# A change to a kernel

A Trainium2 kernel in Tile for eight cores. Each change is traced through the code before it is run; then its result is given, and at the end why.

## The inputs

From the reference program:

~~~python
D_MODEL = 1024
BATCH = 1
SEQ = 128
DEPTH = 2
DEC_BATCH = 1
DEC_SEQ = 512
PAST_LEN = 256
GRID_W = 64
MIX_WIDTH = D_MODEL
ATT_WIDTH = MIX_WIDTH // 2
CONV_WIDTH = MIX_WIDTH - ATT_WIDTH
N_ATT_HEADS = 4
V_HEAD_DIM = ATT_WIDTH // N_ATT_HEADS
QK_HEAD_DIM = V_HEAD_DIM // 2
N_CONV_GROUPS = 8
CONV_K = 3
ROPE_BASE = 10000.0
D_FF = 2816
N_EXPERTS = 8
TOP_K = 2
D_FF_EXPERT = 1408
N_DENSE = (DEPTH + 1) // 2
N_MOE = DEPTH // 2
N_MOD = 6
Q_BLOCK = 128
NORM_EPS = 1e-6
IN_COLS = 3 * ATT_WIDTH + 3 * CONV_WIDTH
kernel_name = 'hybrid_diffattn_shortconv_prefix_dit_step'
_drawn_inputs = setup_float32
def setup_float32(seed: int = 0) -> dict:
    key = jax.random.key(0)
    ks = jax.random.split(key, 21)
    f32 = jnp.float32
    def nrm(k, shape, s):
        return jax.random.normal(k, shape, f32) * s
    return {
        'x_prompt': nrm(ks[0], (BATCH, SEQ, D_MODEL), 1.0),
        'x_sample': nrm(ks[1], (DEC_BATCH, DEC_SEQ, D_MODEL), 1.0),
        'cache_k': nrm(ks[2], (DEC_BATCH, DEPTH, PAST_LEN, N_ATT_HEADS, 2, QK_HEAD_DIM), 1.0),
        'cache_v': nrm(ks[3], (DEC_BATCH, DEPTH, PAST_LEN, N_ATT_HEADS, V_HEAD_DIM), 1.0),
        'c': nrm(ks[4], (DEC_BATCH, D_MODEL), 1.0),
        'c_ctx': nrm(ks[5], (D_MODEL,), 1.0),
        'w_ada': nrm(ks[6], (DEPTH, D_MODEL, N_MOD * D_MODEL), 0.5 * D_MODEL ** -0.5),
        'b_ada': nrm(ks[7], (DEPTH, N_MOD * D_MODEL), 0.01),
        'norm_mix_g': 1.0 + nrm(ks[8], (DEPTH, D_MODEL), 0.02),
        'norm_ffn_g': 1.0 + nrm(ks[9], (DEPTH, D_MODEL), 0.02),
        'w_in': nrm(ks[10], (DEPTH, D_MODEL, IN_COLS), D_MODEL ** -0.5),
        'lambda_qk': nrm(ks[11], (DEPTH, 4, QK_HEAD_DIM), 0.1),
        'subln_g': 1.0 + nrm(ks[12], (DEPTH, V_HEAD_DIM), 0.02),
        'conv_w': nrm(ks[13], (DEPTH, CONV_K, CONV_WIDTH), CONV_K ** -0.5),
        'w_out': nrm(ks[14], (DEPTH, MIX_WIDTH, D_MODEL), MIX_WIDTH ** -0.5),
        'w_gu_dense': nrm(ks[15], (N_DENSE, D_MODEL, 2 * D_FF), D_MODEL ** -0.5),
        'w_down_dense': nrm(ks[16], (N_DENSE, D_FF, D_MODEL), D_FF ** -0.5),
        'w_router': nrm(ks[17], (N_MOE, D_MODEL, N_EXPERTS), D_MODEL ** -0.5),
        'w_gu_moe': nrm(ks[18], (N_MOE, N_EXPERTS, D_MODEL, 2 * D_FF_EXPERT), D_MODEL ** -0.5),
        'w_down_moe': nrm(ks[19], (N_MOE, N_EXPERTS, D_FF_EXPERT, D_MODEL), D_FF_EXPERT ** -0.5),
        'final_g': 1.0 + nrm(ks[20], (D_MODEL,), 0.02),
    }
def setup_float32(seed=0):
    import zlib
    import numpy as np
    out = dict(_drawn_inputs(seed))
    spreads = {}
    factors = {'norm_mix_g': 2.804,
     'norm_ffn_g': 3.576,
     'subln_g': 24.885,
     'final_g': 8.812,
     'cache_k': 8.0,
     'cache_v': 8.0}
    for name, (base, spread) in spreads.items():
        noise = np.random.default_rng([zlib.crc32(name.encode()), seed]).standard_normal(out[name].shape)
        drawn = base * np.exp(spread * noise) if base else spread * noise
        out[name] = __import__('jax').numpy.asarray(drawn.astype(out[name].dtype))
    for name, factor in factors.items():
        out[name] = (out[name] * factor).astype(out[name].dtype)
    return out
def setup_inputs():
    return {k: jnp.asarray(v).astype(jnp.bfloat16) for k, v in setup_float32(0).items()}
~~~

## The kernel

This version passes the check below. Parts that the changes do not touch are left out, as marked.

~~~python
import math
import numpy as np
import concourse.bass as bass
import concourse.tile as tile
from concourse import mybir
from concourse.libnrt import PhysicalAddress
from concourse.replica_groups import get_dma_mask_from_physical, logical_to_physical_core_id
AF = mybir.ActivationFunctionType
ALU = mybir.AluOpType
AX = mybir.AxisListType
BF = mybir.dt.bfloat16
F16 = mybir.dt.float16
F32 = mybir.dt.float32
I32 = mybir.dt.int32
GROUPS = [list(range(8))]
ALL = ("core_a", "core_b", "hbm")
EPS = 1e-6
CAP = 32
REST = 48
def input_shard_spec():
    return {
        "x_prompt": (None, ALL, None),
        "x_sample": (None, ALL, None),
        "c": (None, ALL),
        "c_ctx": (ALL,),
        "w_ada": (None, ALL, None),
        "w_down_dense": (None, ALL, None),
        "w_gu_moe": (None, ALL, None, None),
        "w_down_moe": (None, ALL, None, None),
    }
def _consts():
    c16 = np.zeros((128, 1024), np.float16)
# ... lines 33 to 43 left out
    c16[:, 384:640] = np.tile(np.arange(1, 33), 8)[None, :]
    c16[:, 640:1024] = np.tile(np.arange(33, 81), 8)[None, :]
# ... lines 46 to 57 left out
def kernel(tc, ins, outs):
    from contextlib import ExitStack
    es = ExitStack()
    with es:
        es.enter_context(tc.manual_schedule())
        _body(tc, ins, outs, es, ExitStack)
def _body(tc, ins, outs, es, ExitStack):
    nc = tc.nc
    V, S, T = nc.vector, nc.scalar, nc.tensor
    y_p, y_s, new_k, new_v = outs
    c16_np, cs_np = _consts()
    c16_d = nc.inline_tensor(c16_np, name="c16")
    cs_d = nc.inline_tensor(cs_np, name="cs")
    arena = es.enter_context(tc.sbuf_pool(name="arena", bufs=1))
    st = es.enter_context(tc.sbuf_pool(name="st", bufs=1))
    wk = es.enter_context(tc.sbuf_pool(name="wk", bufs=2))
    early = ExitStack()
    wp = early.enter_context(tc.sbuf_pool(name="wp", bufs=1))
    mx = early.enter_context(tc.sbuf_pool(name="mx", bufs=1))
    big = es.enter_context(tc.psum_pool(name="big", bufs=2))
    sml = es.enter_context(tc.psum_pool(name="sml", bufs=4))
    def pair(dt=F32, n=1024):
        return big.tile([128, n], dt, name="pair", tag="pair")
    def sbank(dt=F32, n=512):
        return sml.tile([128, n], dt, name="sbank", tag="sbank")
    dma = nc.sync.dma_start
    SYNC = mybir.DependencyInfo(mybir.DependencyClass.Sync, mybir.DependencyReason.DATA)
    flight = []
    gates = []
    lim = [2.6]
    def load(out, in_, slow=False):
# ... lines 89 to 93 left out
        for g in gates:
            tc.add_manual_dep(d.ins, g.ins.name, SYNC, reason="paced load")
        gates.clear()
        acc = t
        for e, et in reversed(flight):
            acc += et
            if acc > lim[0]:
                tc.add_manual_dep(d.ins, e.ins.name, SYNC, reason="paced load")
# ... lines 102 to 104 left out
    c16 = st.tile([128, 1024], F16, name="c16t")
    crow = wp.tile([2, 128], BF, name="crow")
# ... lines 107 to 109 left out
    ada = arena.tile([128, 2, 6144], BF, name="ada", offset=0)
    load(ada[:, 0, 0:2048], ins["w_ada"][0, :, 0:2048])
    xr = arena.tile([80, 1024], BF, name="xr", offset=61440)
    dma(out=xr[0:16, :], in_=ins["x_prompt"][0])
    dma(out=xr[16:80, :], in_=ins["x_sample"][0])
    vrow = wp.tile([42, 128], BF, name="vrow")
# ... lines 116 to 119 left out
    brow = wp.tile([96, 128], BF, name="brow")
# ... lines 121 to 123 left out
    win = [arena.tile([128, 8, 512], BF, name="win0", offset=24576), wp.tile([128, 8, 512], BF, name="win1")]
    ck = wp.tile([128, 2, 2, 64], BF, name="ck")
    cv = wp.tile([128, 2, 2, 128], BF, name="cv")
    def win_piece(l, j):
        src = ins["w_in"][l].rearrange("(k p) c -> p k c", p=128)
        if j < 6:
            o = (0, 512, 1024, 2048, 2560, 1536)[j]
            load(win[l][:, :, j * 64:(j + 1) * 64], src[:, :, bass.ds(pid * 64 + o, 64)], True)
        else:
            load(win[l][:, :, 384:512], src[:, :, bass.ds(hd * 128 + 1024, 128)], True)
    def load_ctx(l):
        load(ck[:, l], ins["cache_k"][0, l].rearrange("(t p) h s d -> p t (h s d)", p=128)[:, :, bass.ds(pid * 64, 64)], True)
        load(cv[:, l], ins["cache_v"][0, l].rearrange("(t p) h d -> p t (h d)", p=128)[:, :, bass.ds(hd * 128, 128)], True)
    cw_row = wp.tile([6, 64], BF, name="cw_row")
    dma(out=cw_row[:], in_=ins["conv_w"][:, :, :].rearrange("l j c -> (l j) c")[:, bass.ds(pid * 64, 64)])
    lq = wp.tile([128, 512], BF, name="lq")
    cs = wp.tile([128, 1024], F32, name="cst")
    def loads_first(gate):
        lim[0] = 100.0
        gates.append(gate)
        win_piece(0, 0)
        gates.append(gate)
        win_piece(0, 1)
        gates.append(gate)
        load(ck[:, 0], ins["cache_k"][0, 0].rearrange("(t p) h s d -> p t (h s d)", p=128)[:, :, bass.ds(pid * 64, 64)], True)
        for q in range(2):
            gates.append(gate)
            load(cs[:, q * 512:q * 512 + 512], cs_d[:, q * 512:q * 512 + 512])
    wr = st.tile([128, 8, 8], BF, name="wr")
    def loads_start(gate):
        lim[0] = 4.8
        gates.append(gate)
        win_piece(0, 3)
        win_piece(0, 4)
        win_piece(0, 6)
        load(cv[:, 0], ins["cache_v"][0, 0].rearrange("(t p) h d -> p t (h d)", p=128)[:, :, bass.ds(hd * 128, 128)], True)
        dma(out=lq[:], in_=ins["lambda_qk"][:, :, :].rearrange("l j d -> (l j d)").unsqueeze(0).to_broadcast([128, 512]))
        win_piece(0, 5)
        dma(out=c16[:, 384:1024], in_=c16_d[:, 384:1024])
        dma(out=wr[:], in_=ins["w_router"][0].rearrange("(k p) e -> p k e", p=128))
    wout = [arena.tile([128, 8, 1024], BF, name="wo0", offset=45056), wp.tile([128, 8, 1024], BF, name="wo1")]
    def load_wout(l):
        src = ins["w_out"][l].rearrange("(k p) c -> p k c", p=128)
        for q in (2, 3, 0, 1):
            load(wout[l][:, q * 2:q * 2 + 2, :], src[:, q * 2:q * 2 + 2, :])
    gu = wp.tile([128, 8, 704], BF, name="gu")
    wd = wp.tile([128, 3, 1024], BF, name="wd")
    def loads_mixer0(gate):
        gates.append(gate)
        for q in range(2):
            load(ada[:, 0, 2048 + q * 2048:4096 + q * 2048], ins["w_ada"][0, :, 2048 + q * 2048:4096 + q * 2048])
        load_wout(0)
        gsrc = ins["w_gu_dense"][0].rearrange("(k p) c -> p k c", p=128)
        load_gu(0, 2)
    def load_gu(q0, q1, gate=None):
        if gate:
            gates.append(gate)
        gsrc = ins["w_gu_dense"][0].rearrange("(k p) c -> p k c", p=128)
        for q in range(q0, q1):
            k = slice(q * 2, q * 2 + 2)
            load(gu[:, k, 0:352], gsrc[:, k, bass.ds(pid * 352, 352)])
            load(gu[:, k, 352:704], gsrc[:, k, bass.ds(pid * 352 + 2816, 352)])
    mg = []
    def loads_dense(gate):
        gates.append(gate)
        load(wd[:, 0:2, :], ins["w_down_dense"][0, 0:256, :].rearrange("(k p) c -> p k c", p=128))
        load(wd[0:96, 2, :], ins["w_down_dense"][0, 256:352, :])
        for q in range(3):
            load(ada[:, 1, q * 2048:2048 + q * 2048], ins["w_ada"][1, :, q * 2048:2048 + q * 2048])
        for j in (0, 1, 6, 3, 4, 5):
            win_piece(1, j)
        load_ctx(1)
        load_wout(1)
    def load_mg(k0, k1, gate):
        gates.append(gate)
        for k in range(k0, k1):
            t_ = arena.tile([128, 2816], BF, name=f"mg{k}", offset=k * 5632)
            load(t_[:, 0:1408], ins["w_gu_moe"][0, 0, k * 128:(k + 1) * 128, 0:1408])
            load(t_[:, 1408:2816], ins["w_gu_moe"][0, 0, k * 128:(k + 1) * 128, 1408:2816])
            mg.append(t_)
    mdh = []
    def load_md(gate):
        gates.append(gate)
        md = arena.tile([128, 11, 1024], BF, name="md", offset=45056)
        mdh.append(md)
        src = ins["w_down_moe"][0, 0].rearrange("(k p) c -> p k c", p=128)
        for a, b in ((0, 2), (2, 4), (4, 6), (6, 8), (8, 10), (10, 11)):
            load(md[:, a:b, :], src[:, a:b, :])
# ... lines 212 to 215 left out
    idbf = st.tile([128, 128], BF, name="idbf")
    ones_bf = st.tile([128, 128], BF, name="ones_bf")
    V.memset(ones_bf[:], 1.0)
    ones16 = st.tile([128, 128], F16, name="ones16")
    V.memset(ones16[:], 1.0)
    epst = st.tile([128, 1], F32, name="epst")
    V.memset(epst[:], EPS)
    up = wp.tile([64, 2 + 128], F16, name="up")
    us = wp.tile([64, 2 + 512], F16, name="us")
    V.memset(up[:], 0.0)
    V.memset(us[:], 0.0)
    V.tensor_copy(out=idbf[:], in_=id16)
    id32 = st.tile([128, 128], F32, name="id32")
    V.tensor_copy(out=id32[:], in_=id16)
    junk = st.tile([128, 512], F16, name="junk")
    V.memset(junk[:], 0.0)
    def warm(n):
        ps = sbank()
        for _ in range(n):
            T.matmul(ps[:], lhsT=junk[:, 0:128], rhs=junk[:], start=True, stop=True)
    ps = sbank(BF, 1024)
    T.transpose(ps[:, 0:2], crow[:], idbf[0:2, 0:2])
    cT = st.tile([128, 2], F32, name="cT")
    V.tensor_copy(out=cT[:], in_=ps[:, 0:2])
    sgm = st.tile([128, 2], F32, name="sgm")
    S.activation(out=sgm[:], in_=cT[:], func=AF.Exp, scale=-1.0)
    V.tensor_scalar(out=sgm[:], in0=sgm[:], scalar1=1.0, scalar2=None, op0=ALU.add)
    V.reciprocal(out=sgm[:], in_=sgm[:])
    sc16 = st.tile([128, 2], F16, name="sc16")
    V.tensor_tensor(out=sc16[:], in0=cT[:], in1=sgm[:], op=ALU.mult)
    modp = wp.tile([128, 192], F32, name="modp")
    modg = [arena.tile([128, 8, 32], F32, name="modg0", offset=63488),
            wp.tile([128, 8, 64], F32, name="modg1"), wp.tile([128, 8, 96], F32, name="modg2")]
    mods = st.tile([128, 96, 2], F32, name="mods")
    MR = ((0, 16), (16, 48), (48, 96))
    def exchange(dsts, srcs, patterns, kind="repeat", outs_=None):
        with tc.collective(replica_groups=GROUPS, shared_outs=outs_ or dsts, sems=len(dsts)) as cc:
            incs = [cc.remote_dma_broadcast_einops(d, s, remote_sem=cc.sems[i], **{kind: p})
                    for i, (d, s, p) in enumerate(zip(dsts, srcs, patterns))]
            for i, d in enumerate(dsts):
                cc.wait_inc(cc.sems[i], incs[i], acquire=[d])
    def mod_mms(i):
        t0, t1 = MR[i]
        ps = sbank()
        for t in range(t0, t1):
            l, tt = t // 48, t % 48
            T.matmul(ps[:, 2 * t:2 * t + 2], lhsT=ada[:, l, tt * 128:(tt + 1) * 128], rhs=sc16[:], start=True, stop=True)
        return ps
    def mod_copy(i, ps):
        t0, t1 = MR[i]
        return V.tensor_copy(out=modp[:, 2 * t0:2 * t1], in_=ps[:, 2 * t0:2 * t1])
    def mod_part(i):
        d = mod_copy(i, mod_mms(i))
        mod_send(i)
        return d
    def mod_send(i, cc=None):
        t0, t1 = MR[i]
        if cc is None:
            exchange([modg[i][:]], [modp[:, 2 * t0:2 * t1]], ["R p f -> S p R f"])
        else:
            inc = cc.remote_dma_broadcast_einops(modg[i][:], modp[:, 2 * t0:2 * t1], remote_sem=cc.sems[2], repeat="R p f -> S p R f")
            cc.wait_inc(cc.sems[2], inc, acquire=[modg[i][:]])
    def mod_fin(i):
        t0, t1 = MR[i]
        n = t1 - t0
        V.tensor_reduce(out=mods[:, t0:t1, :].rearrange("p t c -> p (t c)"),
                        in_=modg[i][:].rearrange("p r f -> p f r"), axis=AX.X, op=ALU.add)
        V.tensor_tensor(out=mods[:, t0:t1, :], in0=mods[:, t0:t1, :],
                        in1=bT[:, t0:t1].unsqueeze(2).to_broadcast([128, n, 2]), op=ALU.add)
    loads_first(mod_part(0))
    xT = st.tile([128, 8, 80], F32, name="xT")
    ps = pair(BF, 2048)
# ... lines 288 to 291 left out
    V.tensor_copy(out=xT[:].rearrange("p k t -> p (k t)"), in_=ps[:, 0:640])
    vT = st.tile([128, 42], F32, name="vT")
    V.tensor_copy(out=vT[:], in_=ps[:, 1024:1066])
    bT = st.tile([128, 96], F32, name="bT")
    V.tensor_copy(out=bT[:], in_=ps[:, 1152:1248])
    A = st.tile([128, 4, 8, 5], F32, name="A")
    m5 = st.tile([128, 8, 8, 5], F32, name="m5")
    def bc(ap, n):
        sh = list(ap.shape)
        return ap.to_broadcast(sh[:-1] + [n])
    def make_A(i, l, m, goff):
        src = mods[:, l * 48 + m * 8:l * 48 + m * 8 + 8, :]
        gv = vT[:, goff:goff + 8].unsqueeze(2)
        for a_, b_, c_ in ((0, 1, 0), (1, 5, 1)):
            V.scalar_tensor_tensor(out=A[:, i, :, a_:b_], in0=bc(src[:, :, c_:c_ + 1], b_ - a_), scalar=1.0, in1=bc(gv, b_ - a_), op0=ALU.add, op1=ALU.mult)
    def make_m5(i, l, m):
        src = mods[:, l * 48 + m * 8:l * 48 + m * 8 + 8, :]
        for a_, b_, c_ in ((0, 1, 0), (1, 5, 1)):
            V.tensor_copy(out=m5[:, i, :, a_:b_], in_=bc(src[:, :, c_:c_ + 1], b_ - a_))
    def g5(ap):
        return ap.unsqueeze(3).to_broadcast([128, ap.shape[1], 5, 16])
    def t5(ap):
        return ap.rearrange("p k (g t) -> p k g t", g=5)
    def mod(l, m):
        return mods[:, l * 48 + m * 8:l * 48 + m * 8 + 8, :]
    CR = ((0, 16, 0), (16, 80, 1))
    sqt = {}
    def square_half(half):
        ms = slice(half * 4, half * 4 + 4)
        sq = wk.tile([128, 320], BF, name="sq", tag=f"sq{half}")
        S.activation(out=sq[:], in_=xT[:, ms, :].rearrange("p k t -> p (k t)"), func=AF.Square)
        sqt[half] = sq
    def rstd(parts, scale):
        ps = sbank()
        n = parts[0].shape[-1]
        for i, p in enumerate(parts):
            T.matmul(ps[:, 0:n], lhsT=ones_bf[:], rhs=p, start=(i == 0), stop=(i == len(parts) - 1))
        rs = wk.tile([128, 320], F32, name="rs", tag="rs")
        S.activation(out=rs[:, 0:n], in_=ps[:, 0:n], func=AF.Ln, scale=scale, bias=epst[:])
        S.activation(out=rs[:, 0:n], in_=rs[:, 0:n], func=AF.Exp, scale=-0.5)
        return rs
    def stat_parts():
        return [sqt[h][:, k * 80:(k + 1) * 80] for h in range(2) for k in range(4)]
    KP = (slice(0, 2), slice(2, 5), slice(5, 8))
    def norm_mod(i, B, after=None):
        xa = wk.tile([128, 8, 80], F32, name="xa", tag="xa")
        V.tensor_tensor(out=t5(xa[:]), in0=t5(xT[:]), in1=g5(A[:, i]), op=ALU.mult)
        rs = rstd(stat_parts(), 1.0 / 1024)
        h = wk.tile([128, 8, 80], F16, name="h", tag="h")
# ... lines 341 to 348 left out
    hA = st.tile([128, 5120], F16, name="hA")
    hsA = hA[:, 0:4096].rearrange("p (k f) -> p k f", k=8)
    hpA = hA[:, 4096:5120].rearrange("p (k f) -> p k f", k=8)
    def gather_h(h):
        hsv = hsA.rearrange("p k (r f) -> p k r f", r=8)
        hpv = hpA.rearrange("p k (r f) -> p k r f", r=8)
        pt = "R p k f -> S p k R f"
        exchange([hsv[:, k] for k in KP] + [hpv], [h[:, k, 16:80] for k in KP] + [h[:, :, 0:16]], [pt] * 4)
    def resid(half, mv, g):
        ms = slice(half * 4, half * 4 + 4)
        tm = wk.tile([128, 4, 80], F32, name="tm", tag="tm")
        V.tensor_tensor(out=t5(tm[:]), in0=t5(mv), in1=g5(m5[:, g, ms]), op=ALU.mult)
        V.tensor_tensor(out=xT[:, ms, :], in0=xT[:, ms, :], in1=tm[:], op=ALU.add)
    lam = st.tile([128, 2], F32, name="lam")
    gsub = st.tile([128, 2], F32, name="gsub")
    cwT = wp.tile([64, 6], F32, name="cwT")
    dg = wp.tile([64, 6, 64], F16, name="dg")
    kT = [wp.tile([64, 768], F16, name=f"kT{l}") for l in range(2)]
    LI = [0.8 - 0.6 * math.exp(-0.3 * l) for l in range(2)]
    def small_prep():
        ps = sbank(BF, 1024)
        T.transpose(ps[0:64, 512:518], cw_row[:], idbf[0:6, 0:6])
        for t in range(2):
            T.transpose(ps[0:64, t * 128:(t + 1) * 128], ck[:, 0, t, :], idbf[:])
        V.tensor_copy(out=kT[0][:, 0:256], in_=ps[0:64, 0:256])
        V.tensor_copy(out=cwT[:], in_=ps[0:64, 512:518])
        for j in range(6):
            V.tensor_scalar(out=dg[:, j, :], in0=c16[0:64, 0:64], scalar1=cwT[:, j:j + 1], scalar2=None, op0=ALU.mult)
    def lam_prep():
        lt = wp.tile([128, 4, 64], F32, name="lt")
        lqv = lq[:].rearrange("p (a two d) -> p a two d", two=2, d=64)
        V.tensor_tensor(out=lt[:], in0=lqv[:, :, 0, :], in1=lqv[:, :, 1, :], op=ALU.mult)
        le = st.tile([128, 4], F32, name="le")
        V.tensor_reduce(out=le[:], in_=lt[:], axis=AX.X, op=ALU.add)
        S.activation(out=le[:], in_=le[:], func=AF.Exp)
        for l in range(2):
            V.tensor_tensor(out=lam[:, l:l + 1], in0=le[:, 2 * l + 1:2 * l + 2], in1=le[:, 2 * l:2 * l + 1], op=ALU.subtract)
            V.tensor_scalar(out=lam[:, l:l + 1], in0=lam[:, l:l + 1], scalar1=LI[l], scalar2=None, op0=ALU.subtract)
            V.tensor_scalar(out=gsub[:, l:l + 1], in0=vT[:, 40 + l:41 + l], scalar1=1.0 - LI[l], scalar2=None, op0=ALU.mult)
    def prep_k1():
        ps = sbank(BF, 1024)
        for t in range(2):
            T.transpose(ps[0:64, t * 128:(t + 1) * 128], ck[:, 1, t, :], idbf[:])
        V.tensor_copy(out=kT[1][:, 0:256], in_=ps[0:64, 0:256])
    kvo = st.tile([128, 2, 192], BF, name="kvo")
    convr = wp.tile([64, 8, 80], F16, name="convr")
    attr = wp.tile([128, 8, 80], F16, name="attr")
    def norm_rows(pe, z, n):
        V.reciprocal(out=z[:], in_=z[:])
        V.tensor_scalar(out=pe[:, 0:n], in0=pe[:, 0:n], scalar1=z[:], scalar2=None, op0=ALU.mult)
    def rows_T(pe, n):
        pt = sbank(F16, 1024)
        for j in range(n // 128):
            T.transpose(pt[:, j * 128:(j + 1) * 128], pe[:, j * 128:(j + 1) * 128], id16)
        return pt
    def mixer(l, h, hook=None, hook2=None, pre=None, mid=None):
        gather_h(h)
        outs_ = [attr[:], convr[:]] + ([modg[1][:]] if mid else [])
        with tc.collective(replica_groups=GROUPS, shared_outs=outs_, sems=3) as cc:
            mixer_body(l, cc, hook, hook2, pre, mid)
    def mixer_body(l, cc, hook, hook2, pre, mid):
        w = win[l]
        if pre:
            pre()
        warm(8)
        qks = sbank()
        def proj(dst, c0, n, src, ks=range(8)):
            mms = [T.matmul(dst, lhsT=w[:, k, c0:c0 + n], rhs=src[:, k, :], start=(k == 0), stop=(k == 7)) for k in ks]
            return mms[0]
        mm = proj(qks[:], 0, 128, hsA)
        if hook:
            hook(mm)
        gx = sbank()
        if l:
            proj(gx[:], 192, 128, hsA, range(5))
        u1 = mx.tile([128, 512], F16, name="u1", tag="u1")
        u2 = mx.tile([128, 512], F16, name="u2", tag="u2")
        V.tensor_tensor(out=u1[:], in0=qks[:], in1=cs[:, 0:512], op=ALU.mult)
        V.tensor_tensor(out=u2[:], in0=qks[:], in1=cs[:, 512:1024], op=ALU.mult)
        ro = sbank()
        T.matmul(ro[:], lhsT=id16, rhs=u1[:], start=True, stop=False)
        T.matmul(ro[:], lhsT=perm16, rhs=u2[:], start=False, stop=True)
        proj(gx[:], 192, 128, hsA, range(5 if l else 0, 8))
        qs = mx.tile([64, 512], F16, name="qs", tag="qs")
        qp = mx.tile([64, 128], F16, name="qp", tag="qp")
        kp = mx.tile([64, 128], F16, name="kp", tag="kp")
        v16 = mx.tile([128, 640], F16, name="v16", tag="v16")
        xs = mx.tile([64, 640], F16, name="xs", tag="xs")
        S.activation(out=qs[:], in_=ro[0:64, :], func=AF.Copy)
        V.tensor_copy(out=kT[l][:, 256:768], in_=ro[64:128, :])
        def score(t):
            s1 = pair()
            T.matmul(s1[:, 0:512], lhsT=qs[:, t * 128:(t + 1) * 128], rhs=kT[l][:, 0:512], start=True, stop=True)
            T.matmul(s1[:, 512:768], lhsT=qs[:, t * 128:(t + 1) * 128], rhs=kT[l][:, 512:768], start=True, stop=True)
            return s1
        PT = mx.tile([128, 6, 512], F16, name="PT", tag="PT")
        PTp = mx.tile([128, 128], F16, name="PTp", tag="PTp")
        def put(eng, pt, t):
            dst, src = PT[:, :, t * 128:(t + 1) * 128], pt[:, 0:768].rearrange("p (j q) -> p j q", q=128)
            if eng is S:
                S.activation(out=dst, in_=src, func=AF.Copy)
            else:
                V.tensor_copy(out=dst, in_=src)
        def row_max(sc, n):
            nm = wk.tile([128, 1], F32, name="nm", tag="nm", bufs=4)
            V.tensor_reduce(out=nm[:], in_=sc, axis=AX.X, op=ALU.max, negate=True)
            return nm
        def row_exp(sc, nm, n):
            pe = mx.tile([128, 768], F16, name="pe", tag="pe", bufs=4)
            z = wk.tile([128, 1], F32, name="z", tag="z", bufs=4)
            S.activation(out=pe[:, 0:n], in_=sc, func=AF.Exp, bias=nm[:], accum_out=z[:])
            return pe, z
        warm(2 if l else 0)
        s0, s1 = score(0), score(1)
        pr = sbank()
        proj(pr[:, 0:128], 0, 128, hpA)
        nm0 = row_max(s0[:, 0:768], 768)
        nm1 = row_max(s1[:, 0:768], 768)
        S.activation(out=xs[:, 0:512], in_=gx[64:128, :], func=AF.Copy)
        pe0, z0 = row_exp(s0[:, 0:768], nm0, 768)
        S.activation(out=qp[:], in_=pr[0:64, 0:128], func=AF.Copy, scale=0.125)
        S.activation(out=kp[:], in_=pr[64:128, 0:128], func=AF.Copy)
        pe1, z1 = row_exp(s1[:, 0:768], nm1, 768)
        V.tensor_tensor(out=us[:, 1:513], in0=gx[0:64, :], in1=xs[:, 0:512], op=ALU.mult)
        norm_rows(pe0, z0, 768)
        vs_ = sbank()
        def vals(t):
            for k in range(8):
                T.matmul(vs_[:, t * 128:(t + 1) * 128], lhsT=hsA[:, k, t * 128:(t + 1) * 128], rhs=w[:, k, 384:512], start=(k == 0), stop=(k == 7))
        vals(0)
        warm(2)
        s2 = score(2)
        nm2 = row_max(s2[:, 0:768], 768)
        vals(1)
        T.matmul(pr[:, 384:512], lhsT=qp[:], rhs=kp[:], start=True, stop=True)
        nmp = row_max(pr[:, 384:512], 128)
        pt0 = rows_T(pe0, 768)
        put(S, pt0, 0)
        pe2, z2 = row_exp(s2[:, 0:768], nm2, 768)
        pep, zp = row_exp(pr[:, 384:512], nmp, 128)
        s3 = score(3)
        norm_rows(pe1, z1, 768)
        nm3 = row_max(s3[:, 0:768], 768)
        vals(2)
        pt1 = rows_T(pe1, 768)
        norm_rows(pe2, z2, 768)
        pe3, z3 = row_exp(s3[:, 0:768], nm3, 768)
        norm_rows(pep, zp, 128)
        vals(3)
        put(V, pt1, 1)
        S.activation(out=v16[:, 0:512], in_=vs_[:], func=AF.Copy)
        if mid:
            mid[0]()
        pt2 = rows_T(pe2, 768)
        norm_rows(pe3, z3, 768)
        put(S, pt2, 2)
        ptp = rows_T(pep, 128)
        pt3 = rows_T(pe3, 768)
        put(V, pt3, 3)
        S.activation(out=PTp[:], in_=ptp[:, 0:128], func=AF.Copy)
        for k in range(8):
            T.matmul(pr[:, 128:256], lhsT=hpA[:, k, :], rhs=w[:, k, 384:512], start=(k == 0), stop=(k == 7))
        T.matmul(pr[:, 256:320], lhsT=kp[:], rhs=c16[0:64, 0:64], start=True, stop=True)
        V.tensor_copy(out=v16[:, 512:640], in_=pr[:, 128:256])
        V.tensor_copy(out=kvo[:, l, :], in_=pr[:, 128:320])
        if mid:
            mid[1](cc)
        po = [sbank(), sbank()]
        def pv(t):
            op = po[t // 2][:, (t % 2) * 128:(t % 2) * 128 + 128]
            for j in range(6):
                lhs = cv[:, l, j, :] if j < 2 else v16[:, (j - 2) * 128:(j - 1) * 128]
                T.matmul(op, lhsT=lhs, rhs=PT[:, j, t * 128:(t + 1) * 128], start=(j == 0), stop=(j == 5))
        ato = mx.tile([128, 8, 80], F16, name="ato", tag="ato")
        pv(0)
        pv(1)
        T.matmul(po[0][:, 256:384], lhsT=v16[:, 512:640], rhs=PTp[:], start=True, stop=True)
        S.activation(out=ato[:, 0:4, 16:80], in_=po[0][:, 0:256].rearrange("p (r f) -> p r f", r=4), func=AF.Copy)
        V.tensor_copy(out=ato[:, :, 0:16], in_=po[0][:, 256:384].rearrange("p (r f) -> p r f", r=8))
        pv(2)
        pv(3)
        V.tensor_copy(out=ato[:, 4:8, 16:80], in_=po[1][:, 0:256].rearrange("p (r f) -> p r f", r=4))
        p2 = pair()
        proj(p2[:, 0:128], 192, 128, hpA)
        proj(p2[0:64, 128:256], 320, 64, hpA)
        gb = sbank()
        proj(gb[0:64, :], 320, 64, hsA)
        gbs = mx.tile([64, 640], F16, name="gbs", tag="gbs")
        S.activation(out=xs[:, 512:640], in_=p2[64:128, 0:128], func=AF.Copy)
        V.tensor_tensor(out=up[:, 1:129], in0=p2[0:64, 0:128], in1=xs[:, 512:640], op=ALU.mult)
        S.activation(out=gbs[:, 512:640], in_=p2[0:64, 128:256], func=AF.Copy)
        pcv = pair()
        cvo = mx.tile([64, 8, 80], F16, name="cvo", tag="cvo")
        o = mx.tile([128, 320], F32, name="o", tag="o")
        o16 = mx.tile([128, 320], F16, name="o16", tag="o16")
        conv2 = mx.tile([128, 4, 80], F16, name="conv2", tag="conv2")
        if True:
            i0 = cc.remote_dma_broadcast_einops(attr[:], ato[:], remote_sem=cc.sems[0], rearrange="R p S f -> S p R f")
            cc.wait_inc(cc.sems[0], i0, acquire=[attr[:]])
            sqs = []
            for q in range(2):
                oq = o[:, q * 160:(q + 1) * 160]
                od = V.scalar_tensor_tensor(out=oq.rearrange("p (h t) -> p h t", h=2), in0=attr[:, 4 * q + 1:4 * q + 4:2, :], scalar=lam[:, l:l + 1], in1=attr[:, 4 * q:4 * q + 3:2, :], op0=ALU.mult, op1=ALU.add)
                sq = wk.tile([128, 320], BF, name="sqo", tag=f"sq{q}")
                S.activation(out=sq[:, 0:160], in_=oq, func=AF.Square)
                sqs.append(sq)
            V.tensor_copy(out=gbs[:, 0:512], in_=gb[0:64, :])
            r2s = [rstd([sqs[q][:, 0:160]], 1.0 / 128) for q in range(2)]
            for j in range(3):
                T.matmul(pcv[0:64, 0:512], lhsT=dg[:, l * 3 + j, :], rhs=us[:, j:j + 512], start=(j == 0), stop=(j == 2))
            for j in range(3):
                T.matmul(pcv[0:64, 512:640], lhsT=dg[:, l * 3 + j, :], rhs=up[:, j:j + 128], start=(j == 0), stop=(j == 2))
            V.tensor_tensor(out=cvo[:, :, 16:80], in0=pcv[0:64, 0:512].rearrange("p (r f) -> p r f", r=8), in1=gbs[:, 0:512].rearrange("p (r f) -> p r f", r=8), op=ALU.mult)
            V.tensor_tensor(out=cvo[:, :, 0:16], in0=pcv[0:64, 512:640].rearrange("p (r f) -> p r f", r=8), in1=gbs[:, 512:640].rearrange("p (r f) -> p r f", r=8), op=ALU.mult)
            i1 = cc.remote_dma_broadcast_einops(convr[:], cvo[:], remote_sem=cc.sems[1], rearrange="R p S f -> S p R f")
            cc.wait_inc(cc.sems[1], i1, acquire=[convr[:]])
            warm(2)
            for q in range(2):
                V.scalar_tensor_tensor(out=o16[:, q * 160:(q + 1) * 160], in0=o[:, q * 160:(q + 1) * 160], scalar=gsub[:, l:l + 1], in1=r2s[q][:, 0:160], op0=ALU.mult, op1=ALU.mult)
            V.tensor_copy(out=conv2[0:64], in_=convr[:, 0::2, :])
            cd = V.tensor_copy(out=conv2[64:128], in_=convr[:, 1::2, :])
            hook2(cd)
        warm(3)
        if mid:
            mid[2]()
        wo = wout[l]
        pw = [sbank(), sbank()]
        off = lambda m: (m % 4) * 80
        for hp in range(2):
# ... lines 578 to 587 left out
    send = st.tile([128, 8, 8, 80], F16, name="send")
# ... lines 589 to 602 left out
    def dense(h, hook, hooks2):
# ... lines 604 to 606 left out
        act = wp.tile([128, 3, 640], F16, name="act")
        for j in range(3):
# ... lines 609 to 621 left out
            sg = wk.tile([128, 640], F16, name="sg", tag="sg")
# ... lines 623 to 639 left out
    def moe(h):
        early.close()
        late = es.enter_context(tc.sbuf_pool(name="late", bufs=1, reuse_waits="tile"))
        cnts = []
        kvall = late.tile([128, 8, 384], BF, name="kvall")
        def tail_io(mm):
            exchange([kvall[:]], [kvo[:].rearrange("p l f -> p (l f)")], ["R p f -> S p R f"])
            for l in range(2):
                dma(out=new_k[0, l].rearrange("t h s d -> t (h s) d"), in_=kvall[:, :, l * 192 + 128:l * 192 + 192])
                dma(out=new_v[0, l], in_=kvall[:, 0::2, l * 192:l * 192 + 128])
        warm(8)
        xrow = late.tile([80, 1024], F32, name="xrow")
        grow = late.tile([80, 1024], F16, name="grow")
        yr = late.tile([80, 1024], BF, name="yr")
        yA = late.tile([80, 8, 1024], BF, name="yA")
        rsA = late.tile([80, 8], F32, name="rsA")
        fgr = late.tile([80, 1024], BF, name="fgr")
        gT = late.tile([128, 8, 80], F16, name="gT")
        def to_rows(dst, src, dt, idn):
            ps = pair(dt, 1024 if dt is F32 else 2048)
            for k in range(8):
                T.transpose(ps[0:80, k * 128:(k + 1) * 128], src[:, k, :], idn)
            for q in range(2):
                S.activation(out=dst[:, q * 512:q * 512 + 512], in_=ps[0:80, q * 512:q * 512 + 512], func=AF.Copy)
        lp = sbank()
        rows = late.tile([80, 1024], F16, name="rows")
        for k in range(8):
# ... lines 667 to 670 left out
            if k % 4 == 3:
                S.activation(out=rows[:, k // 4 * 512:k // 4 * 512 + 512], in_=rp[0:80, 0:512], func=AF.Copy)
        lg = late.tile([80, 8], F32, name="lg")
        m8 = late.tile([80, 8], F32, name="m8")
        V.max(out=m8[:], in_=lp[0:80, 0:8])
        rt = late.tile([80, 8], F16, name="rt")
        V.tensor_scalar(out=rt[:], in0=lp[0:80, 0:8], scalar1=m8[:, 1:2], scalar2=None, op0=ALU.is_ge)
        pp = sbank()
        T.matmul(pp[0:80, 0:8], lhsT=tri16[0:80, 0:80], rhs=rt[:], start=True, stop=True)
        T.matmul(pp[:, 16:24], lhsT=ones16[0:80, :], rhs=rt[:], start=True, stop=True)
        warm(3)
        pos = late.tile([80, 8], F32, name="pos")
        V.scalar_tensor_tensor(out=pos[:], in0=pp[0:80, 0:8], scalar=1.0, in1=rt[:], op0=ALU.add, op1=ALU.mult)
        gates_ = late.tile([80, 8], F32, name="gates")
        cntm = late.tile([128, 8], F32, name="cntm")
        cnta = late.tile([128, 8, 8], F32, name="cnta")
        def gate_values():
            V.tensor_copy(out=lg[:], in_=lp[0:80, 0:8])
            nm = late.tile([80, 1], F32, name="nm1")
            V.tensor_scalar(out=nm[:], in0=m8[:, 0:1], scalar1=-1.0, scalar2=None, op0=ALU.mult)
            ge = late.tile([80, 8], F32, name="ge")
            S.activation(out=ge[:], in_=lg[:], func=AF.Exp, bias=nm[:])
            V.tensor_tensor(out=ge[:], in0=ge[:], in1=rt[:], op=ALU.mult)
            gz = late.tile([80, 1], F32, name="gz")
            V.tensor_reduce(out=gz[:], in_=ge[:], axis=AX.X, op=ALU.add)
            V.reciprocal(out=gz[:], in_=gz[:])
            V.tensor_scalar(out=gates_[:], in0=ge[:], scalar1=gz[:], scalar2=None, op0=ALU.mult)
        def moe_pass(pool, base, cap, iota, first):
            n = cap * 8
# ... lines 700 to 702 left out
            sel = pool.tile([80, 8, cap], F16, name=f"sel{base}")
# ... lines 704 to 706 left out
            if first:
                for a_, b_, c_ in CR:
                    V.tensor_copy(out=gT[:, :, a_:b_], in_=bc(mod(1, 5)[:, :, c_:c_ + 1], b_ - a_))
                XS = pool.tile([128, 8, 8, cap], F16, name="XS")
                XR = pool.tile([128, 8, 8, cap], F16, name="XR")
            else:
                XS = send[:].rearrange("p a b c -> p (a b c)")[:, 0:64 * cap].rearrange("p (k e s) -> p k e s", k=8, e=8)
                XR = hA[:, 0:64 * cap].rearrange("p (k e s) -> p k e s", k=8, e=8)
# ... lines 715 to 729 left out
            if first:
                with tc.collective(replica_groups=GROUPS, shared_outs=[XR[:], cnta[:]], sems=5) as cc:
                    inc = [cc.remote_dma_broadcast_einops(XR[:, 2 * q:2 * q + 2], XS[:, 2 * q:2 * q + 2], remote_sem=cc.sems[q], rearrange="R p k S f -> S p k R f") for q in range(4)]
                    ic = cc.remote_dma_broadcast_einops(cnta[:], cntm[:], remote_sem=cc.sems[4], repeat="R p f -> S p R f")
                    for q in range(4):
                        cc.wait_inc(cc.sems[q], inc[q], acquire=[XR[:, 2 * q:2 * q + 2]])
                    cc.wait_inc(cc.sems[4], ic, acquire=[cnta[:]])
                gate_values()
                cmx = late.tile([1, 1], F32, name="cmx")
                V.tensor_reduce(out=cmx[:], in_=cnta[0:1].rearrange("p r e -> p (r e)"), axis=AX.X, op=ALU.max)
                cnt = late.tile([1, 1], I32, name="cnt")
# ... lines 741 to 744 left out
                pb = late.tile([128, 1], F16, name="probe")
# ... lines 746 to 750 left out
            selg = pool.tile([80, nt, 8, 16], F16, name=f"selg{base}")
            for i in range(nt):
                V.tensor_tensor(out=selg[:, i], in0=sel[:, :, i * 16:(i + 1) * 16], in1=gates_[:].unsqueeze(2).to_broadcast([80, 8, 16]), op=ALU.mult)
            ac = pool.tile([128, 11, n], F16, name=f"ac{base}")
            for j0 in range(0, 11, per):
# ... lines 756 to 762 left out
                if j0 == 0:
# ... lines 764 to 766 left out
                    G = pool.tile([128, nt, 80], F16, name=f"G{base}")
# ... lines 768 to 771 left out
                sg = wk.tile([128, 640], F16, name="sg", tag="sg")
# ... lines 773 to 775 left out
            YS = pool.tile([128, nt, 1024], F16, name=f"YS{base}")
            YR = pool.tile([128, nt, 1024], F16, name=f"YR{base}")
            cols = (slice(0, 256), slice(256, 544), slice(544, 832), slice(832, 1024))
            ssq = pool.tile([80, 4], F32, name=f"ssq{base}")
            def down(q):
                c = cols[q]
                w_ = c.stop - c.start
                for i in range(nt):
                    yp = sbank()
                    o = 0
                    for j in range(11):
                        T.matmul(yp[:, o:o + w_], lhsT=ac[:, j, i * 128:(i + 1) * 128], rhs=mdh[0][:, j, c], start=(j == 0), stop=(j == 10))
                    if i % 2 == 0:
                        V.tensor_copy(out=YS[:, i, c], in_=yp[:, o:o + w_])
                    else:
                        S.activation(out=YS[:, i, c], in_=yp[:, o:o + w_], func=AF.Copy)
            def scatter(q):
                c = cols[q]
                w_ = c.stop - c.start
                po = sbank()
                for i in range(nt):
                    T.matmul(po[0:80, 0:w_], lhsT=G[:, i, :], rhs=YR[:, i, c], start=(i == 0), stop=(i == nt - 1))
                tm = late.tile([80, 288], F32, name="tmr", tag="tmr", bufs=2)
                V.tensor_tensor(out=tm[:, 0:w_], in0=po[0:80, 0:w_], in1=grow[:, c], op=ALU.mult)
                V.tensor_tensor(out=xrow[:, c], in0=xrow[:, c], in1=tm[:, 0:w_], op=ALU.add)
                S.activation(out=tm[:, 0:w_], in_=xrow[:, c], func=AF.Square, accum_out=ssq[:, q:q + 1])
                V.tensor_tensor(out=yr[:, c], in0=xrow[:, c], in1=fgr[:, c], op=ALU.mult)
            sm = pool.tile([80, 2], F32, name=f"sm{base}")
            rsv = sm[:, 1:2]
            with tc.collective(replica_groups=GROUPS, shared_outs=[YR[:], yA[:], rsA[:]], sems=9) as cc:
                def ysend(q):
                    c = cols[q]
                    inc = cc.remote_dma_broadcast_einops(YR[:, :, c], YS[:, :, c], remote_sem=cc.sems[q], rearrange="R (S p) i f -> S (R p) i f")
                    cc.wait_inc(cc.sems[q], inc, acquire=[YR[:, :, c]])
                def xsend(q):
                    c = cols[q]
                    inc = cc.remote_dma_broadcast_einops(yA[:, :, c], yr[:, c], remote_sem=cc.sems[4 + q], repeat="R p f -> S p R f")
                    cc.wait_inc(cc.sems[4 + q], inc, acquire=[yA[:, :, c]])
                down(0)
                ysend(0)
# ... lines 816 to 832 left out
                inc = cc.remote_dma_broadcast_einops(rsA[:].unsqueeze(2), rsv, remote_sem=cc.sems[8], repeat="R p f -> S p R f")
                cc.wait_inc(cc.sems[8], inc, acquire=[rsA[:]])
            for r in range(8):
                if r in (3, 6):
# ... lines 837 to 843 left out
        def rest():
            with tc.sbuf_pool(name="mc2", bufs=1) as mc2:
                S.preload_act_table_set("silu_and_others")
                moe_pass(mc2, CAP, REST, c16[0:80, 640:1024], False)
# ... lines 848 to 855 left out
    def mod_mm():
        mps.append(mod_mms(1))
    def mod_cp(cc):
        lam_prep()
        mod_copy(1, mps[0])
        mod_send(1, cc)
    def mod_mid2():
        mod_fin(1)
        make_m5(2, 0, 2)
        make_A(1, 0, 4, 16)
        make_m5(1, 0, 3)
    mixer(0, h, loads_mixer0, lambda d: load_gu(2, 4, d), small_prep, (mod_mm, mod_cp, mod_mid2))
    h = norm_mod(1, 1)
    def after_gu():
        mod_part(2)
    def after_down():
        mod_fin(2)
        make_A(2, 1, 1, 8)
        make_m5(4, 1, 0)
        make_m5(5, 1, 3)
        make_m5(6, 1, 2)
        make_A(3, 1, 4, 24)
        prep_k1()
    dense(h, loads_dense, (after_gu, after_down))
    h = norm_mod(2, 4)
    def mixer1_loads(mm):
        load_mg(0, 6, mm)
# ... lines 883 to 889 left out
~~~

## The check

Each version is built for the chip and then run in the instruction-level simulator with its race detector on. The run must end, and the outputs must be finite and agree with the reference within bounds. A version can fail by a data race, a semaphore race, a deadlock, NaN or inf, wrong values, a read of memory that it has not written, or a refusal by the build. The simulator fills memory that was never written with NaN and refuses most reads of bytes that still belong to an earlier tile. Tile gives a tile its slot at its first write; tiles of one tag take their slots in the order in which the code first writes them, while other ready work may be reordered; a deadlock over slots is found when the kernel is built.

## Change 1, to the kernel above

~~~diff
--- before.py
+++ after.py
@@ -75,11 +75,15 @@
     wp = early.enter_context(tc.sbuf_pool(name="wp", bufs=1))
     mx = early.enter_context(tc.sbuf_pool(name="mx", bufs=1))
     big = es.enter_context(tc.psum_pool(name="big", bufs=2))
-    sml = es.enter_context(tc.psum_pool(name="sml", bufs=4))
+    sml = [es.enter_context(tc.psum_pool(name=f"sml{i}", bufs=1)) for i in range(4)]
+    turn = [0]
     def pair(dt=F32, n=1024):
         return big.tile([128, n], dt, name="pair", tag="pair")
-    def sbank(dt=F32, n=512):
-        return sml.tile([128, n], dt, name="sbank", tag="sbank")
+    def sbank(dt=F32, n=512, i=None):
+        if i is None:
+            i = turn[0] % 4
+        turn[0] = i + 1
+        return sml[i].tile([128, n], dt, name="sbank", tag="sbank")
     dma = nc.sync.dma_start
     SYNC = mybir.DependencyInfo(mybir.DependencyClass.Sync, mybir.DependencyReason.DATA)
     flight = []
@@ -256,7 +260,7 @@
                 cc.wait_inc(cc.sems[i], incs[i], acquire=[d])
     def mod_mms(i):
         t0, t1 = MR[i]
-        ps = sbank()
+        ps = pair() if i == 1 else sbank()
         for t in range(t0, t1):
             l, tt = t // 48, t % 48
             T.matmul(ps[:, 2 * t:2 * t + 2], lhsT=ada[:, l, tt * 128:(tt + 1) * 128], rhs=sc16[:], start=True, stop=True)
@@ -396,8 +400,8 @@
     def norm_rows(pe, z, n):
         V.reciprocal(out=z[:], in_=z[:])
         V.tensor_scalar(out=pe[:, 0:n], in0=pe[:, 0:n], scalar1=z[:], scalar2=None, op0=ALU.mult)
-    def rows_T(pe, n):
-        pt = sbank(F16, 1024)
+    def rows_T(pe, n, i):
+        pt = sbank(F16, 1024, i)
         for j in range(n // 128):
             T.transpose(pt[:, j * 128:(j + 1) * 128], pe[:, j * 128:(j + 1) * 128], id16)
         return pt
@@ -411,21 +415,21 @@
         if pre:
             pre()
         warm(8)
-        qks = sbank()
+        qks = sbank(i=0)
         def proj(dst, c0, n, src, ks=range(8)):
             mms = [T.matmul(dst, lhsT=w[:, k, c0:c0 + n], rhs=src[:, k, :], start=(k == 0), stop=(k == 7)) for k in ks]
             return mms[0]
         mm = proj(qks[:], 0, 128, hsA)
         if hook:
             hook(mm)
-        gx = sbank()
+        gx = sbank(i=1)
         if l:
             proj(gx[:], 192, 128, hsA, range(5))
         u1 = mx.tile([128, 512], F16, name="u1", tag="u1")
         u2 = mx.tile([128, 512], F16, name="u2", tag="u2")
         V.tensor_tensor(out=u1[:], in0=qks[:], in1=cs[:, 0:512], op=ALU.mult)
         V.tensor_tensor(out=u2[:], in0=qks[:], in1=cs[:, 512:1024], op=ALU.mult)
-        ro = sbank()
+        ro = sbank(i=2)
         T.matmul(ro[:], lhsT=id16, rhs=u1[:], start=True, stop=False)
         T.matmul(ro[:], lhsT=perm16, rhs=u2[:], start=False, stop=True)
         proj(gx[:], 192, 128, hsA, range(5 if l else 0, 8))
@@ -458,31 +462,36 @@
             z = wk.tile([128, 1], F32, name="z", tag="z", bufs=4)
             S.activation(out=pe[:, 0:n], in_=sc, func=AF.Exp, bias=nm[:], accum_out=z[:])
             return pe, z
-        warm(2 if l else 0)
+        vs_ = sbank(i=3)
+        def vals(t):
+            for k in range(8):
+                T.matmul(vs_[:, t * 128:(t + 1) * 128], lhsT=hsA[:, k, t * 128:(t + 1) * 128], rhs=w[:, k, 384:512], start=(k == 0), stop=(k == 7))
+        vals(0)
+        S.activation(out=xs[:, 0:512], in_=gx[64:128, :], func=AF.Copy)
+        V.tensor_tensor(out=us[:, 1:513], in0=gx[0:64, :], in1=xs[:, 0:512], op=ALU.mult)
         s0, s1 = score(0), score(1)
-        pr = sbank()
+        pr = sbank(i=0)
         proj(pr[:, 0:128], 0, 128, hpA)
         nm0 = row_max(s0[:, 0:768], 768)
+        p2 = sbank(i=1)
+        proj(p2[:, 0:128], 192, 128, hpA)
+        proj(p2[0:64, 128:256], 320, 64, hpA)
+        gbs = mx.tile([64, 640], F16, name="gbs", tag="gbs")
         nm1 = row_max(s1[:, 0:768], 768)
-        S.activation(out=xs[:, 0:512], in_=gx[64:128, :], func=AF.Copy)
         pe0, z0 = row_exp(s0[:, 0:768], nm0, 768)
         S.activation(out=qp[:], in_=pr[0:64, 0:128], func=AF.Copy, scale=0.125)
         S.activation(out=kp[:], in_=pr[64:128, 0:128], func=AF.Copy)
         pe1, z1 = row_exp(s1[:, 0:768], nm1, 768)
-        V.tensor_tensor(out=us[:, 1:513], in0=gx[0:64, :], in1=xs[:, 0:512], op=ALU.mult)
+        S.activation(out=xs[:, 512:640], in_=p2[64:128, 0:128], func=AF.Copy)
+        S.activation(out=gbs[:, 512:640], in_=p2[0:64, 128:256], func=AF.Copy)
         norm_rows(pe0, z0, 768)
-        vs_ = sbank()
-        def vals(t):
-            for k in range(8):
-                T.matmul(vs_[:, t * 128:(t + 1) * 128], lhsT=hsA[:, k, t * 128:(t + 1) * 128], rhs=w[:, k, 384:512], start=(k == 0), stop=(k == 7))
-        vals(0)
-        warm(2)
         s2 = score(2)
         nm2 = row_max(s2[:, 0:768], 768)
         vals(1)
         T.matmul(pr[:, 384:512], lhsT=qp[:], rhs=kp[:], start=True, stop=True)
         nmp = row_max(pr[:, 384:512], 128)
-        pt0 = rows_T(pe0, 768)
+        V.tensor_tensor(out=up[:, 1:129], in0=p2[0:64, 0:128], in1=xs[:, 512:640], op=ALU.mult)
+        pt0 = rows_T(pe0, 768, 2)
         put(S, pt0, 0)
         pe2, z2 = row_exp(s2[:, 0:768], nm2, 768)
         pep, zp = row_exp(pr[:, 384:512], nmp, 128)
@@ -490,30 +499,28 @@
         norm_rows(pe1, z1, 768)
         nm3 = row_max(s3[:, 0:768], 768)
         vals(2)
-        pt1 = rows_T(pe1, 768)
+        pt1 = rows_T(pe1, 768, 1)
         norm_rows(pe2, z2, 768)
         pe3, z3 = row_exp(s3[:, 0:768], nm3, 768)
         norm_rows(pep, zp, 128)
         vals(3)
+        for k in range(8):
+            T.matmul(pr[:, 128:256], lhsT=hpA[:, k, :], rhs=w[:, k, 384:512], start=(k == 0), stop=(k == 7))
+        T.matmul(pr[:, 256:320], lhsT=kp[:], rhs=c16[0:64, 0:64], start=True, stop=True)
         put(V, pt1, 1)
         S.activation(out=v16[:, 0:512], in_=vs_[:], func=AF.Copy)
         if mid:
             mid[0]()
-        pt2 = rows_T(pe2, 768)
+        pt2 = rows_T(pe2, 768, 2)
         norm_rows(pe3, z3, 768)
         put(S, pt2, 2)
-        ptp = rows_T(pep, 128)
-        pt3 = rows_T(pe3, 768)
+        ptp = rows_T(pep, 128, 1)
+        pt3 = rows_T(pe3, 768, 3)
         put(V, pt3, 3)
         S.activation(out=PTp[:], in_=ptp[:, 0:128], func=AF.Copy)
-        for k in range(8):
-            T.matmul(pr[:, 128:256], lhsT=hpA[:, k, :], rhs=w[:, k, 384:512], start=(k == 0), stop=(k == 7))
-        T.matmul(pr[:, 256:320], lhsT=kp[:], rhs=c16[0:64, 0:64], start=True, stop=True)
         V.tensor_copy(out=v16[:, 512:640], in_=pr[:, 128:256])
         V.tensor_copy(out=kvo[:, l, :], in_=pr[:, 128:320])
-        if mid:
-            mid[1](cc)
-        po = [sbank(), sbank()]
+        po = [sbank(i=2), sbank(i=1)]
         def pv(t):
             op = po[t // 2][:, (t % 2) * 128:(t % 2) * 128 + 128]
             for j in range(6):
@@ -528,15 +535,8 @@
         pv(2)
         pv(3)
         V.tensor_copy(out=ato[:, 4:8, 16:80], in_=po[1][:, 0:256].rearrange("p (r f) -> p r f", r=4))
-        p2 = pair()
-        proj(p2[:, 0:128], 192, 128, hpA)
-        proj(p2[0:64, 128:256], 320, 64, hpA)
-        gb = sbank()
+        gb = sbank(i=3)
         proj(gb[0:64, :], 320, 64, hsA)
-        gbs = mx.tile([64, 640], F16, name="gbs", tag="gbs")
-        S.activation(out=xs[:, 512:640], in_=p2[64:128, 0:128], func=AF.Copy)
-        V.tensor_tensor(out=up[:, 1:129], in0=p2[0:64, 0:128], in1=xs[:, 512:640], op=ALU.mult)
-        S.activation(out=gbs[:, 512:640], in_=p2[0:64, 128:256], func=AF.Copy)
         pcv = pair()
         cvo = mx.tile([64, 8, 80], F16, name="cvo", tag="cvo")
         o = mx.tile([128, 320], F32, name="o", tag="o")
@@ -545,6 +545,8 @@
         if True:
             i0 = cc.remote_dma_broadcast_einops(attr[:], ato[:], remote_sem=cc.sems[0], rearrange="R p S f -> S p R f")
             cc.wait_inc(cc.sems[0], i0, acquire=[attr[:]])
+            if mid:
+                mid[1](cc)
             sqs = []
             for q in range(2):
                 oq = o[:, q * 160:(q + 1) * 160]
@@ -565,12 +567,12 @@
             warm(2)
             for q in range(2):
                 V.scalar_tensor_tensor(out=o16[:, q * 160:(q + 1) * 160], in0=o[:, q * 160:(q + 1) * 160], scalar=gsub[:, l:l + 1], in1=r2s[q][:, 0:160], op0=ALU.mult, op1=ALU.mult)
+            if mid:
+                mid[2]()
             V.tensor_copy(out=conv2[0:64], in_=convr[:, 0::2, :])
             cd = V.tensor_copy(out=conv2[64:128], in_=convr[:, 1::2, :])
             hook2(cd)
         warm(3)
-        if mid:
-            mid[2]()
         wo = wout[l]
         pw = [sbank(), sbank()]
         off = lambda m: (m % 4) * 80
~~~

### Trace

1. Hunks in the diff's order.
 - `sml` (one PSUM pool, `bufs=4`) becomes four pools with `bufs=1`; `turn` picks the pool for every `sbank()` without `i`.
 - `mod_mms(1)` takes a `pair()`; the other parts keep `sbank()`.
 - `rows_T` takes a pool index.
 - `qks`, `gx`, `ro` are pinned to 0, 1, 2.
 - `vs_` (3), `vals(0)` and the `xs`/`us` reads of `gx` move up; `warm(2 if l else 0)` and `warm(2)` go; `pr` is 0; `p2` becomes `sbank(i=1)`; `gbs` moves up.
 - `pt0` is 2 and the `up` write moves before it.
 - `pt1`, `pt2`, `ptp`, `pt3` are 1, 2, 1, 3; the two late `pr` groups move up; `mid[1]` leaves; `po` is 2 and 1.
 - The old `p2` block goes; `gb` is 3.
 - `mid[1](cc)` goes after the first `wait_inc`; `mid[2]()` goes before the `conv2` copies.

2. PSUM space. `big` holds 2 tiles of 1024 F32 = 4 KiB, so 4 banks. Four pools of one 2 KiB tile are 4 banks. The sum is 8, the same as before. `sbank(F16, 1024)` is also 2 KiB.

3. Does pinning deadlock inside the mixer? It is enough that each new owner's predecessor has its last reader issued earlier.
 - Pool 0: `qks` is read by `u1` and `u2` on Vector, both before `pr`.
 - Pool 1: `gx` is read by the moved `S.activation(out=xs[:, 0:512]...)` and the `us` multiply, both before `p2`. `p2` is read by `xs[:, 512:640]`, `gbs[:, 512:640]` and `up`, all before `pt1`. `put(V, pt1, 1)` precedes `ptp`; the `PTp` copy precedes `po[1]`.
 - Pool 2: `ro` is read by `qs` and `kT`, before `pt0`; `put(S, pt0, 0)` precedes `pt2`; `put(S, pt2, 2)` precedes `po[0]`.
 - Pool 3: `vs_` is read by `v16[:, 0:512]`, before `pt3`; `put(V, pt3, 3)` precedes `gb`.
 No cycle arises there.

4. After `gb`, `turn` is 4. The two `rstd` tiles take pools 0 and 1: `pr`'s last reader is the `kvo` copy, and `po[1]`'s is the `ato[:, 4:8, ...]` copy, both earlier. `warm(2)` takes 2 and `warm(3)` takes 3, after the `gbs[:, 0:512]` copy of `gb`. `pw` takes 0 and 1, whose `rstd` readers are issued. This closes too.

5. Do the pairs jam? The order is `s0`, `s1`, `s2`, `s3`, the `mod_mms(1)` tile, `pcv`. The modulation tile needs a slot of `s2`, whose last reader is `pe2`'s exp, before `mid[0]`. `pcv` can take the slot of `s3`, or of the modulation tile whose `mod_copy` now comes before the convolution matmuls. Columns 32 to 95 are written and the same columns are read.

6. Accumulation bits. By the Trainium skill's PSUM page, a first matmul clears bits of its whole bank on the quadrants written. In `vs_`, `pr` and `p2` each group finishes before the next starts, so a clear harms no open sum. The late `pr` groups use columns 128 to 319, apart from 384 to 511, which `pep` reads; Tile orders two engines on one bank of a tensor.

7. Moved data. `up` and `us` edge zeros are untouched. `gbs` is written in two parts before `cvo` reads it. `lam` is written by `lam_prep` in `mid[1]`, before the `od` instruction reads `lam[:, l:l + 1]`. `gsub` is written there too. `modg[1]` is acquired in `mod_send` before `mod_fin` in `mid[2]`. Semaphore 2 keeps its single increment and wait. No stale read appears.

8. Places the diff did not pin. Formerly any free slot of four served a new tile: the old mixer held `pr` and `vs_` while others went through the remaining two. Now an unpinned tile k must have the pool of tile k-4 whether or not another is free. Which unpinned tile lives past four more calls? In `moe`, `lp = sbank()` is written by the router matmuls and read by `V.max`, by `rt`, and last by `gate_values`: `V.tensor_copy(out=lg[:], in_=lp[0:80, 0:8])`. `gate_values()` is called after the first exchange of `XR`.

9. Count the calls. Let `lp` have pool s. Lines 667 to 670 are partly left out; `rp[0:80, 0:512]` is emptied at `k % 4 == 3`, so two tiles `rp` exist, in `sbank` or `pair`. If `sbank`: s+1 and s+2, `pp` s+3, and `warm(3)` gets pool s again. If `pair`: `pp` s+1, `warm(3)` s+2, and the matmuls filling `XS` (lines 715 to 729, left out) reach pool s after one more tile, if they use `sbank`.

10. Follow the first case. The `warm(3)` matmuls write pool s, so TensorE waits until the `lg` copy has read `lp`. The body runs under `tc.manual_schedule()`, which suggests program order on each queue. On Vector the `lg` copy stands behind the exchange's results and the `XS` work in program order; `XS` needs TensorE matmuls that stand after `warm(3)`. TensorE waits for Vector, and Vector for TensorE. Is there an earlier release? `gate_values` is the only place `lg` is made, and the diff does not move it. Only lifting the copy ahead of the `XS` work would break the cycle; the copy's data is ready early, so a reordering scheduler could do that.

11. Other long holders: `mod_part(2)` copies at once, and `down` and `scatter` empty each tile in turn. `dense` is partly left out; nothing is claimed for it.

12. Weighing. The mixer's pinning, the moves and the semaphores hold. The fixed rotation meets `lp`, held across more than three later `sbank()` calls, and its release stands behind TensorE work queued after the tile that needs its pool. The build, which looks for slot cycles, should find this. The doubt is the unseen `rp` lines and any reordering. The forecast is a deadlock.

Verdict before the run: it deadlocks (chance of passing: 20 in 100).

### Result

The version deadlocked.

~~~text
concourse.bass_interp.DeadlockException: Deadlock detected!
Tile sbank_1615 (needed by I-1616, InstMatmult from kernel.py::239) is waiting for a slot of tag 'sbank' (without tag= or offset=, a tile's tag is its name) of pool 'sml0' (bufs=1); all of that tag's slots are held by sbank_1585.
If the tiles on a line above must be live at the same time, raise bufs= for their tag or give some of them another tag.
Core 0, ins I-1617, InstMatmult from kernel.py::239 deadlocked waiting for instruction I-1616, InstMatmult from kernel.py::239 to start in instruction I-1617
Core 0, ins I-1618, InstMatmult from kernel.py::239 deadlocked waiting for instruction I-1617, InstMatmult from kernel.py::239 to start in instruction I-1618
Core 0, ins I-1632, InstMatmult from kernel.py::723 deadlocked waiting for instruction I-1618, InstMatmult from kernel.py::239 to start in instruction I-1632
Core 0, ins I-1633, InstMatmult from kernel.py::723 deadlocked waiting for instruction I-1632, InstMatmult from kernel.py::723 to start in instruction I-1633
Core 0, ins I-1634, InstTensorCopy from kernel.py::731 deadlocked waiting for instruction I-1633, InstMatmult from kernel.py::723 to complete in instruction I-1634
Core 0, ins I-1634, InstTensorCopy from kernel.py::731 deadlocked waiting for instruction I-1632, InstMatmult from kernel.py::723 to complete in instruction I-1634
Core 0, ins I-1636, InstMatmult from kernel.py::723 deadlocked waiting for instruction I-1633, InstMatmult from kernel.py::723 to start in instruction I-1636
Core 0, ins I-1638, InstActivation from kernel.py::729 deadlocked waiting for instruction I-1636, InstMatmult from kernel.py::723 to complete in instruction I-1638
Core 0, ins I-1638, InstActivation from kernel.py::729 deadlocked waiting for instruction I-1637, InstMatmult 
~~~

## Trying a fix

Steps 8 to 10 found it. On pool 'sml0', sbank_1615 is the `warm(3)` tile and sbank_1585 is `lp`; I-1634 is the Vector copy behind the later matmuls. The last read of `lp` must precede `XS`; the `lg` copy can follow `rt` directly.

~~~diff
--- before.py
+++ after.py
@@ -678,4 +678,5 @@
         rt = late.tile([80, 8], F16, name="rt")
         V.tensor_scalar(out=rt[:], in0=lp[0:80, 0:8], scalar1=m8[:, 1:2], scalar2=None, op0=ALU.is_ge)
+        V.tensor_copy(out=lg[:], in_=lp[0:80, 0:8])
         pp = sbank()
         T.matmul(pp[0:80, 0:8], lhsT=tri16[0:80, 0:80], rhs=rt[:], start=True, stop=True)
@@ -688,5 +689,4 @@
         cnta = late.tile([128, 8, 8], F32, name="cnta")
         def gate_values():
-            V.tensor_copy(out=lg[:], in_=lp[0:80, 0:8])
             nm = late.tile([80, 1], F32, name="nm1")
             V.tensor_scalar(out=nm[:], in0=m8[:, 0:1], scalar1=-1.0, scalar2=None, op0=ALU.mult)
~~~

All three reads of `lp` now stand on Vector before `pos` and the `XS` copies, and need only the router matmuls. `warm(3)` can then take pool 0. `lg` is a separate F32 tile, so its values and the space total stay the same. The remaining risk is `pp`: the read of its count columns is not printed and would jam pool 3 if it followed the `XS` loop. Other unprinted holders later in `moe_pass` add a smaller doubt. Chance of passing: 83 in 100.

The patched version passed the check.

The run confirms that with the `lg` copy placed after `rt`, the deadlock is gone and no second fault shows; it was not run on a chip. The patch cures the fault: the pools and pinned mixer stay, and only the copy's place ahead of `pos` and the exchange is new. "must precede `XS`" is too strong, since another home for `lp` could also serve. The worry over `pp`, a guess at left-out lines, did not come true.

## Why change 1 failed

The rule, from the message and the code: a one-slot tag gives its slot on only after the holder's last reader, which here was queued behind work that waits for the matmuls needing the slot. In the passing kernel `bufs=4` let `warm(3)` take any free slot, such as one `rp` had left, while `lp` kept its own.

On a chip. The build stops while the instructions are being ordered, so no program exists and nothing reaches a chip.

The trace in hindsight. Steps 8 to 10 decided it, and the cause is the real one. Step 9's first case is the one that happened.

Three statements are false. Step 8 says that an unpinned tile k must have the pool of tile k-4; that is sure only where no pinned call stands among the calls since then, because a pinned call resets `turn` (the first `rstd` tile after `gb` takes pool 0, while the tile four calls earlier, `pt3`, has pool 3). From `lp` to `warm(3)` no call is pinned, so the count there stands. The second is in step 10: "behind the exchange's results". Here `cc.wait_inc` executes nothing and holds no engine, and the `lg` copy reads only `lp`, so only the queue order behind the `XS` work holds it. The third is "Only lifting the copy ahead of the `XS` work would break the cycle": holding `lp` outside the rotation would break it too.

Step 9 rested on left-out `rp` lines, and step 10 guessed from `manual_schedule` that queues keep program order. The result settles both: three later tiles stand between, and the copy was not lifted ahead. Steps 3 to 7 agree with the patched version, which keeps the mixer's pinning and passes. No second fault was named, and none showed.

To carry over. When a shared pool of n slots becomes n one-slot pools taken in rotation, check every tile that still has a read to come when its pool comes round again, n calls later if nothing resets the turn: its last reader must not wait, through data or through the order of a queue, for work that stands behind the first write of the tile that takes that pool.
